# A change to a kernel

A Trainium2 kernel in raw Bass. Each change is traced through the code before it is run; then its result is given, and at the end why.

## The inputs

From the reference program:

~~~python
D_MODEL = 2048
BATCH = 1
SEQ = 256
DEPTH = 2
CHUNK = 64
Q_BLOCK = 128
HEAD_DIM = 128
N_HEADS = D_MODEL // HEAD_DIM
H_SB = N_HEADS // 3
H_FOX = N_HEADS // 3
H_DIFF = N_HEADS - H_SB - H_FOX
MIX_WIDTH = N_HEADS * HEAD_DIM
DIFF_HALF = HEAD_DIM // 2
N_IN = 3 * MIX_WIDTH + H_FOX
N_EXPERTS = 16
N_GROUPS = 4
EXPERTS_PER_GROUP = N_EXPERTS // N_GROUPS
TOP_K = 2
D_EXPERT = D_MODEL // 4
EPS = 1e-6
kernel_name = 'hybrid_diff_sb_fox_groupmoe_trunk'
_drawn_inputs = setup_inputs
def setup_inputs(seed: int = 0) -> dict:
    key = jax.random.key(seed)
    ks = jax.random.split(key, 24)
    f32 = jnp.float32
    nrm = lambda k, shape, sc: jax.random.normal(k, shape, f32) * sc
    gain = lambda k, shape: 1.0 + 0.02 * jax.random.normal(k, shape, f32)
    res_scale = (2.0 * DEPTH) ** -0.5
    return {
        'x': jax.random.normal(ks[0], (BATCH, SEQ, D_MODEL), f32),
        'attn_norm': gain(ks[1], (DEPTH, D_MODEL)),
        'w_in': nrm(ks[2], (DEPTH, D_MODEL, N_IN), D_MODEL ** -0.5),
        'b_forget': jax.random.uniform(ks[3], (DEPTH, H_FOX), f32, 1.0, 6.0),
        'qnorm_diff': gain(ks[4], (DEPTH, DIFF_HALF)),
        'knorm_diff': gain(ks[5], (DEPTH, DIFF_HALF)),
        'lam_q1': nrm(ks[6], (DEPTH, DIFF_HALF), 0.1),
        'lam_k1': nrm(ks[7], (DEPTH, DIFF_HALF), 0.1),
        'lam_q2': nrm(ks[8], (DEPTH, DIFF_HALF), 0.1),
        'lam_k2': nrm(ks[9], (DEPTH, DIFF_HALF), 0.1),
        'subln_diff': gain(ks[10], (DEPTH, HEAD_DIM)),
        'onorm_sb': gain(ks[11], (DEPTH, HEAD_DIM)),
        'qnorm_fox': gain(ks[12], (DEPTH, HEAD_DIM)),
        'knorm_fox': gain(ks[13], (DEPTH, HEAD_DIM)),
        'onorm_fox': gain(ks[14], (DEPTH, HEAD_DIM)),
        'w_out': nrm(ks[15], (DEPTH, MIX_WIDTH, D_MODEL), MIX_WIDTH ** -0.5 * res_scale),
        'ffn_norm': gain(ks[16], (DEPTH, D_MODEL)),
        'w_router': nrm(ks[17], (D_MODEL, N_EXPERTS), D_MODEL ** -0.5),
        'router_bias': nrm(ks[18], (N_EXPERTS,), 0.01),
        'w_gate': nrm(ks[19], (DEPTH, N_EXPERTS, D_MODEL, D_EXPERT), D_MODEL ** -0.5),
        'w_up': nrm(ks[20], (DEPTH, N_EXPERTS, D_MODEL, D_EXPERT), D_MODEL ** -0.5),
        'w_down': nrm(ks[21], (DEPTH, N_EXPERTS, D_EXPERT, D_MODEL), D_EXPERT ** -0.5 * res_scale),
    }
def setup_inputs(seed=0):
    import zlib
    import numpy as np
    out = dict(_drawn_inputs(seed))
    spreads = {}
    factors = {}
    for name, (base, spread) in spreads.items():
        noise = np.random.default_rng([zlib.crc32(name.encode()), seed]).standard_normal(out[name].shape)
        drawn = base * np.exp(spread * noise) if base else spread * noise
        out[name] = jnp.asarray(drawn.astype(out[name].dtype))
    for name, factor in factors.items():
        out[name] = (out[name] * factor).astype(out[name].dtype)
    return out
~~~

## The kernel

This version passes the check below. Parts that the changes do not touch are left out, as marked.

~~~python
from contextlib import ExitStack, contextmanager
import numpy as np
import concourse.bass as bass
from concourse import mybir
F32 = mybir.dt.float32
F32R = mybir.dt.float32r
I32 = mybir.dt.int32
U32 = mybir.dt.uint32
ALU = mybir.AluOpType
ACT = mybir.ActivationFunctionType
AX = mybir.AxisListType.X
P = 128
D, SEQ, DEPTH = 2048, 256, 2
NT = SEQ // P
NC = D // P
HD = 128
NH = D // HD
HB = HC = NH // 3
HA = NH - HB - HC
WIN = 3 * D
FPAD = HC + 1
NE, NG, F = 16, 4, D // 4
EG = NE // NG
EPS = 1e-6
SLOTS = P
BIG = 1e30
NOWHERE = 1048576.0
# ... lines 28 to 33 stand in the diff
NBLOCKS = (IN_UNITS + OUT_UNITS) // 4
RAW = 4
CUT = 4
QA, KA, VA = 0, HA * HD, 2 * HA * HD
QB, KB, VB = 3 * HA * HD, (3 * HA + HB) * HD, (3 * HA + 2 * HB) * HD
QC = 3 * (HA + HB) * HD
KC, VC = QC + HC * HD, QC + 2 * HC * HD
HEADS = [(g, i) for i in range(HA) for g in "abc" if i < {"a": HA, "b": HB, "c": HC}[g]]
QKV = {"a": (QA, KA, VA), "b": (QB, KB, VB), "c": (QC, KC, VC)}
MIX = {"a": 0, "b": HA, "c": HA + HB}
HALVES_A = 4 * HA
NORMS = HALVES_A + 2 * HC
SPAN = P + SEQ
# ... lines 47 to 55 left out
_at = 0
for _name, _n in (("ident", P), ("before", P), ("ones", P), ("before2", P), ("upto", P), ("after", P),
                  ("ndist", SPAN), ("causal", P), ("slot", P), ("token", NT), ("gcode", NT * NG),
                  ("ecode", NT * NE), ("rbias", NE)):
# ... lines 60 to 65 stand in the diff
    def put(name, v):
        t[:, CN[name][0]:CN[name][1]] = v
    put("ident", i == j)
    put("before", i < j)
# ... lines 70 to 73 left out
    q = np.concatenate([np.broadcast_to(i, (P, P)), np.broadcast_to(i + P, (P, SEQ))], 1)
    k = np.concatenate([np.arange(P), np.arange(SEQ)])[None, :]
# ... lines 76 to 99 left out
class Tally:
    def __init__(self, e, sems, start=None, counted=()):
# ... lines 102 to 110 left out
    def due(self, k, n=1):
        e = self.e
        self.n[k] = self.n.get(k, 0) + n
        if k in self.reg:
            if k not in self.base:
                self.base[k] = e.snap(self.reg[k])
            value = self.base[k] + self.n[k]
        else:
            a, b = FIXED[k]
            value = self.start.get(k, 0) + self.n[k] + self.layer * a
            if b:
                if "rounds" not in self.base:
                    self.base["rounds"] = e.snap(self.rounds)
                value = value + self.base["rounds"] * b
        return value
    def fence(self):
        self.e.sem_inc(self.sems["fence"], 1)
    def by(self, k, n):
        return self.due(k, n - self.n.get(k, 0))
    def ahead(self, k, n):
        value = self.due(k, n)
        self.n[k] -= n
        return value
# ... lines 134 to 140 left out
    def loop(self, cm):
        self.fence()
        self.settle()
        fixed = {k: n for k, n in self.n.items() if k not in self.reg}
        with cm as i:
            self.base.clear()
            yield i
            self.settle()
            now = {k: n for k, n in self.n.items() if k not in self.reg}
            assert all(n == fixed.get(k, 0) for k, n in now.items()), (fixed, now)
# ... lines 151 to 161 left out
    def one_round(self):
        e = self.e
        go = e.alloc_register("go")
        self.fence()
        e.reg_mov(go, 1)
        self.settle()
        with self.loop(e.While(lambda: e.snap(go))):
            before = dict(self.n)
            yield
            e.wait_ge(self.sems["again_ready"], self.due("again_ready"))
            self.fence()
            e.reg_mov(go, e.value_load(self.again, min_val=0, max_val=1))
            if self.tells:
                e.sem_inc(self.sems["again_read"], 1)
            for k in self.n:
                if k not in self.reg:
                    assert self.n[k] - before.get(k, 0) in (0, FIXED[k][1]), (k, self.n[k])
                    self.n[k] = before.get(k, 0)
            e.reg_add(self.rounds, self.rounds, 1)
def trunk(nc, x_in, in_units, forget_w, out_units, expert_units, norms, small_in, const_in, router_in,
          rows_dram, picks_dram, out):
    with ExitStack() as ctx:
# ... lines 184 to 187 left out
        bank = [ctx.enter_context(nc.psum_tensor(f"bank{i}", [P, COLS], F32)) for i in range(8)]
        x = sb("x", [P, NT, D])
        xh = sb("xh", [P, NC, SEQ], F32R)
        xl = sb("xl", [P, NC, SEQ], F32R)
        proj = sb("proj", [P, NT, WIN])
# ... lines 193 to 195 left out
        wh = sb("wh", [P, CUT, HALF], F32R)
        wl = sb("wl", [P, CUT, HALF], F32R)
# ... lines 198 to 201 left out
        actTh = sb("actTh", [P, F // P, SLOTS], F32R)
        actTl = sb("actTl", [P, F // P, SLOTS], F32R)
# ... lines 204 to 219 left out
        def table(at, width, form=None, **sizes):
# ... lines 221 to 226 left out
        slots = table(480, 4 * NE, "p (n k) -> p n k", k=4)
# ... lines 228 to 233 left out
        ident, after, upto = cst("ident"), cst("after"), cst("upto")
        before, ones = cst("before"), cst("ones")
# ... lines 236 to 240 left out
        gathered = [spare[:, b * D:(b + 1) * D] for b in range(2)]
        expert_out = [spare[:, (2 + b) * D:(3 + b) * D] for b in range(2)]
        picked = gathered + expert_out
        act_tmp = spare[:, 4 * D:4 * D + F]
        act_rec = spare[:, 4 * D + F:4 * D + 2 * F]
# ... lines 246 to 252 stand in the diff
        for i in range(2):
            S[f"gather_landed{i}"] = sem(f"gather_landed{i}")
            S[f"scattered{i}"] = sem(f"scattered{i}")
        def tally(e, start=None, counted=(), tells=True):
            t = Tally(e, S, start, counted)
# ... lines 258 to 261 left out
        def _(e):
# ... lines 263 to 267 left out
            def load(units, at):
                for j in range(RAW):
                    e.wait_ge(S["lo_ready"], t_.due("lo_ready", 2))
# ... lines 271 to 280 left out
            e.wait_ge(S["x_ready"], NT * (2 * DEPTH + 1))
# ... lines 282 to 285 left out
        def _(e):
            t_ = tally(e, start={"out_ready": 1},
                       counted=("xt_banked", "out_ready", "scattered0", "scattered1"))
            with t_.layers() as layer:
# ... lines 290 to 305 left out
                def gather(k):
                    e.indirect_dma_start(gathered[k % 2], None, rows_dram[:, :],
                                         bass.IndirectOffsetOnAxis(ap=tok_at[:, k % NE, :], axis=0),
                                         bounds_check=SEQ - 1, oob_is_err=False)\
                        .then_inc(S[f"gather_landed{k % 2}"], 16)
                def scatter(k):
                    e.wait_ge(S["out_ready"], t_.due("out_ready"))
                    t_.fence()
                    e.indirect_dma_start(picks_dram[:, :],
                                         bass.IndirectOffsetOnAxis(ap=put_at[:, k, :], axis=0),
                                         expert_out[k % 2], None,
                                         bounds_check=2 * SEQ - 1, oob_is_err=False)\
                        .then_inc(S[f"scattered{k % 2}"], 16)
                def freed(k):
                    e.wait_ge(S[f"scattered{k % 2}"], t_.due(f"scattered{k % 2}", 16))
                    t_.fence()
                    e.sem_inc(S["out_free"], 1)
                with t_.one_round():
                    e.wait_ge(S["tables_ready"], t_.due("tables_ready"))
# ... lines 325 to 343 stand in the diff
        @block.scalar
        def _(e):
            act_ = nc.scalar.activation
            t_ = tally(e, start={"block_out": 2}, counted=(
                "cut_free", "raw_landed0", "raw_landed1", "raw_landed2", "raw_landed3",
                "xt_banked", "act_banked", "out_free", "act_done"))
            def cut(h):
                if h % 2 == 0:
                    e.wait_ge(S[f"raw_landed{h // 2 % RAW}"], t_.due(f"raw_landed{h // 2 % RAW}", 16))
                e.wait_ge(S["cut_free"], t_.due("cut_free"))
                act_(wh[:, h % CUT, :], raw[:, h // 2 % RAW, h % 2 * HALF:(h % 2 + 1) * HALF], ACT.Copy)\
                    .then_inc(S["hi_ready"], 1)
            def root(n):
                e.wait_ge(S["log_ready"], t_.due("log_ready"))
                act_(stat[:, 1, :, 0:n], stat[:, 0, :, 0:n], ACT.Ln).then_inc(S["act_done"], 1)
                e.wait_ge(S["act_done"], t_.due("act_done"))
                act_(stat[:, 1, :, 0:n], stat[:, 1, :, 0:n], ACT.Exp, scale=-0.5).then_inc(S["root_ready"], 1)
            def norm_rows():
# ... lines 362 to 364 left out
                for g in range(NC // 2):
                    e.wait_ge(S["t_banked"], t_.due("t_banked"))
                    act_(xh[:, 2 * g:2 * g + 2, :], bank[4 + g % 4][:, :].rearrange("p (c n) -> p c n", c=2),
                         ACT.Copy).then_inc(S["t_hi"], 1)
            e.wait_ge(S["start_landed"], 32)
            act_(rth[:, :, :], router_raw, ACT.Copy).then_inc(S["router_ready"], 1)
            e.wait_ge(S["router_ready"], 2)
            e.wait_ge(S["x_landed"], 16 * NT)
            with t_.layers():
# ... lines 374 to 376 left out
                act_(fch[:, :, :], fcr[:, :, :], ACT.Copy).then_inc(S["f_hi"], 1)
                e.wait_ge(S["lam_dots"], t_.due("lam_dots"))
                act_(lam[:, 0:2], lam[:, 0:2], ACT.Exp).then_inc(S["lam_exp"], 1)
                e.wait_ge(S["f_ready"], t_.due("f_ready"))
                act_(logf[:, 1, :, :], logf[:, 1, :, :], ACT.Exp).then_inc(S["act_done"], 1)
                e.wait_ge(S["act_done"], t_.due("act_done"))
                act_(logf[:, 1, :, :], logf[:, 1, :, :], ACT.Ln, bias=1.0).then_inc(S["f_log"], 1)
# ... lines 384 to 386 left out
                e.wait_ge(S["block_out"], t_.due("block_out", IN_UNITS // 4))
# ... lines 388 to 399 left out
                act_(ndcT[:, :], bank[6][0:HC, 0:SEQ], ACT.Copy, scale=-1.0).then_inc(S["dT_ready"], 1)
                def query(i):
                    g, _ = HEADS[i]
                    e.wait_ge(S["q_banked"], t_.by("q_banked", i + 1))
                    scale = {"a": sml("gqa"), "b": float(HD) ** -0.5, "c": sml("gqc")}[g]
                    act_(qkT[:, i % 2, 0, :], bank[4][:, 0:SEQ], ACT.Copy, scale=scale)\
                        .then_inc(S["qT_ready"], 1)
                def scores(i):
                    g, _ = HEADS[i]
                    b = i % 2
                    if g == "b":
# ... lines 411 to 413 left out
                        act_(score[:, b, 0, :], bank[2 * b][:, 0:SPAN], ACT.Copy).then_inc(S["z_ready"], 1)
                        e.wait_ge(S["nabs_ready"], t_.due("nabs_ready"))
                        act_(score[:, b, 1, :], score[:, b, 1, :], ACT.Exp).then_inc(S["act_done"], 1)
# ... lines 417 to 428 left out
                def turned(i):
                    g, _ = HEADS[i]
                    b = i % 2
                    if g == "b":
                        e.wait_ge(S["sum_ready"], t_.due("sum_ready"))
                        act_(score[:, b, 1, :], score[:, b, 1, :], ACT.Exp).then_inc(S["a_ready"], 1)
                        return
                    e.wait_ge(S["m_banked"], t_.by("m_banked", i + 1))
                    act_(wT[:, b, :], bank[6][:, 0:SPAN], ACT.Copy).then_inc(S["wT_ready"], 1)
                def output(i):
# ... lines 439 to 442 left out
                    at = (MIX[g] + h) * HD
                    for t in range(NT):
                        scale = soft[:, i % 3, 3, 2 * t:2 * t + 1] if g == "c" else 1.0
                        last = act_(rows[:, t, at:at + HD], bank[7][:, t * HD:(t + 1) * HD], ACT.Copy,
                                    scale=scale)
# ... lines 448 to 459 left out
                for t in range(NT):
                    act_(proj[:, t, 0:D], rows[:, t, :], ACT.Square).then_inc(S["sq_ready"], 1)
                root(NH)
                for g in range(NC // 2):
                    e.wait_ge(S["t_banked"], t_.due("t_banked"))
                    for c in (2 * g, 2 * g + 1):
                        gain = sml("goa" if c < HA else "gob" if c < HA + HB else "goc")
                        last = act_(xh[:, c, :], bank[4 + g % 4][:, c % 2 * SEQ:(c % 2 + 1) * SEQ], ACT.Copy,
                                    scale=gain)
                    last.then_inc(S["t_hi"], 1)
                with t_.loop(e.Fori(0, OUT_UNITS // RAW)):
                    for h in range(2 * RAW):
                        cut(h)
                e.wait_ge(S["x_ready"], t_.due("x_ready", NT))
                norm_rows()
# ... lines 475 to 517 stand in the diff
                mm(out, xh[:, at, tok], rl, start=False, stop=False)
                return mm(out, xl[:, at, tok], rh, start=False, stop=stop)
            def turn_rows():
                for g in range(NC // 2):
                    if g >= 4:
                        e.wait_ge(S["t_lo"], t_.due("t_lo"))
                    for c in range(2):
                        for t in range(NT):
                            at = (2 * c + t) * P
                            last = e.transpose(bank[4 + g % 4][:, at:at + P],
# ... lines 528 to 530 left out
            def blocks():
                for b in range(2):
                    e.wait_ge(S["block_out"], t_.due("block_out"))
                    for h in range(2 * RAW):
                        e.wait_ge(S["lo_ready"], t_.due("lo_ready"))
# ... lines 536 to 541 left out
                        last.then_inc(S["cut_free"], 1)
            def turn(i):
                g, h = HEADS[i]
                for k, done in enumerate(("q_banked", "k_banked")):
                    at = QKV[g][k] + h * HD
# ... lines 547 to 589 left out
            def output(i):
                g, h = HEADS[i]
                b = i % 2
                at = QKV[g][2] + h * HD
# ... lines 594 to 597 left out
                if i:
                    e.wait_ge(S["o_ready"], t_.due("o_ready"))
                mm(bank[7][:, 0:HD], wT[:, b, 0:P], proj[:, 0, at:at + HD], start=True, stop=True)
                for u in range(NT):
# ... lines 602 to 646 stand in the diff
            with t_.layers():
                e.wait_ge(S["rows_ready"], t_.due("rows_ready", NT))
                turn_rows()
                e.wait_ge(S["f_lo"], t_.due("f_lo"))
                for t in range(NT):
                    for c in range(NC):
                        last = three(bank[4][:, t * 8:t * 8 + FPAD], c, slice(t * P, (t + 1) * P),
                                     fch[:, c, :], fcl[:, c, :], c == 0, c == NC - 1)
                last.then_inc(S["f_banked"], 1)
                with t_.loop(e.Fori(0, IN_UNITS // RAW // 2)):
# ... lines 657 to 696 left out
                for t in range(NT):
                    last = mm(bank[5][:, NT * NE:(NT + 1) * NE], ones, route[:, 7, t, :],
                              start=(t == 0), stop=(t == NT - 1))
                last.then_inc(S["rank_banked"], 1)
                with t_.one_round():
                    for k in range(NE):
                        e.wait_ge(S["chosen_ready"], t_.due("chosen_ready"))
                        for t in range(NT):
                            last = mm(bank[6][:, 4 * k:4 * k + 4], chosen[:, k % 2, t, :], info[:, t, k, :],
# ... lines 706 to 721 stand in the diff
                                wh[:, h % CUT, :].bitcast(F32), ALU.subtract).then_inc(S["lo_ready"], 1)
            def blocks(n, empty):
                def one(behind):
                    for h in range(2 * RAW):
                        cut(h)
# ... lines 727 to 729 left out
                with t_.loop(e.Fori(0, n // 2 - 1)) as i:
# ... lines 731 to 733 left out
                e.wait_ge(S["cut_free"], t_.due("cut_free", 2 * RAW * n))
                empty(n - 1, 1)
                e.wait_ge(S["block_out"], t_.due("block_out", n))
            def refine(n, scale):
# ... lines 738 to 743 left out
                v.tensor_tensor(r, y, y, ALU.mult).then_inc(S["dve_done"], 1)
                e.wait_ge(S["dve_done"], t_.due("dve_done"))
                v.tensor_tensor(r, r, ms, ALU.mult).then_inc(S["dve_done"], 1)
                e.wait_ge(S["dve_done"], t_.due("dve_done"))
                v.tensor_scalar(r, r, -0.5, 1.5, ALU.mult, ALU.add).then_inc(S["dve_done"], 1)
                e.wait_ge(S["dve_done"], t_.due("dve_done"))
                v.tensor_tensor(r, r, y, ALU.mult).then_inc(S["dve_done"], 1)
                e.wait_ge(S["dve_done"], t_.due("dve_done"))
            def norm_rows():
# ... lines 753 to 764 left out
                for g in range(NC // 2):
                    e.wait_ge(S["t_hi"], t_.due("t_hi"))
                    k = slice(2 * g, 2 * g + 2)
                    v.tensor_tensor(xl[:, k, :], bank[4 + g % 4][:, :].rearrange("p (c n) -> p c n", c=2),
                                    xh[:, k, :].bitcast(F32), ALU.subtract).then_inc(S["t_lo"], 1)
# ... lines 770 to 779 left out
            e.sem_inc(S["lo_ready"], 2 * RAW)
            e.sem_inc(S["block_out"], 2)
            e.sem_inc(S["x_ready"], NT)
            e.sem_inc(S["again_read"], 4)
            e.sem_inc(S["out_ready"], 1)
            e.sem_inc(S["out_free"], 2)
            with t_.layers():
# ... lines 787 to 796 left out
                for k in range(2):
                    ins = v.tensor_tensor_reduce(out=scratch, in0=vec[:, 2 * k, :], in1=vec[:, 2 * k + 1, :],
                                                 scale=1.0, scalar=0.0, op0=ALU.mult, op1=ALU.add,
# ... lines 800 to 805 left out
                v.tensor_tensor(lam[:, 2:3], lam[:, 0:1], lam[:, 1:2], ALU.subtract).then_inc(S["dve_done"], 1)
# ... lines 807 to 810 left out
                for t in range(NT):
                    ins = v.tensor_tensor(logf[:, 0, t, :], bank[4][:, t * 8:t * 8 + HC], sml("bf"), ALU.add)
# ... lines 813 to 832 left out
                for t in range(NT):
                    e.wait_ge(S["sq_ready"], t_.due("sq_ready"))
                    ins = v.tensor_reduce(stat[:, 0, t, HALVES_A:NORMS],
# ... lines 836 to 840 left out
                for t in range(NT):
                    scaled_heads(proj[:, t, 0:HALVES_A * 64], stat[:, 2, t, 0:HALVES_A], HALVES_A)
                    ins = scaled_heads(proj[:, t, QC:QC + 2 * HC * HD], stat[:, 2, t, HALVES_A:NORMS], 2 * HC)
# ... lines 844 to 850 left out
                def scores(i):
# ... lines 852 to 864 left out
                        v.tensor_tensor(z, w, z, ALU.subtract).then_inc(S["dve_done"], 1)
# ... lines 866 to 872 left out
                    if g == "a":
                        slope = 2.0 ** (-8.0 * (h + 1) / HA)
                        for k in range(2):
                            ins = v.scalar_tensor_tensor(out=score[:, b, k, :], in0=cst("ndist"), scalar=slope,
                                                         in1=bank[2 * b + k][:, 0:SPAN], op0=ALU.mult, op1=ALU.add)
                    else:
# ... lines 879 to 882 left out
                        ins = v.scalar_tensor_tensor(out=s[:, 2 * P:SPAN], in0=lg[:, 2 * P:SPAN],
# ... lines 884 to 887 left out
                    for t, r in enumerate(ROWS):
                        ins = v.tensor_reduce(soft[:, m, 0, 2 * t:2 * t + ns], score[:, b, 0:ns, r], AX, ALU.max)
# ... lines 890 to 903 left out
                    for t, r in enumerate(ROWS):
                        ins = v.tensor_scalar(score[:, b, 1, r], score[:, b, 1, r],
# ... lines 906 to 908 left out
                    for t, r in enumerate(ROWS):
                        ins = v.scalar_tensor_tensor(out=score[:, b, 0, r], in0=score[:, b, 0, r],
# ... lines 911 to 935 left out
                for t in range(NT):
                    e.wait_ge(S["sq_ready"], t_.due("sq_ready"))
                    ins = v.tensor_reduce(stat[:, 0, t, 0:NH],
# ... lines 939 to 953 left out
                def to_x(j, b):
# ... lines 955 to 957 left out
                    last.then_inc(S["block_out"], 1)
# ... lines 959 to 966 left out
                v.tensor_scalar(R(0), R(0), 1.0, None, ALU.add).then_inc(S["dve_done"], 1)
                e.wait_ge(S["dve_done"], t_.due("dve_done"))
                v.reciprocal(R(0), R(0)).then_inc(S["dve_done"], 1)
# ... lines 970 to 976 left out
                v.tensor_tensor(pairs[:, :, 5:6], m[:, :, 2:3], m[:, :, 3:4], ALU.add).then_inc(S["dve_done"], 1)
                e.wait_ge(S["dve_done"], t_.due("dve_done"))
                v.tensor_reduce(few[:, 0, :], pairs[:, :, :], AX, ALU.max).then_inc(S["dve_done"], 1)
                e.wait_ge(S["dve_done"], t_.due("dve_done"))
                by = lambda k: few[:, k, :].rearrange("p (t g) -> p t g", t=NT)
                v.tensor_reduce(few[:, 1, 0:NT], by(0), AX, ALU.max).then_inc(S["dve_done"], 1)
                e.wait_ge(S["dve_done"], t_.due("dve_done"))
                v.tensor_tensor(by(2), by(0), over(few[:, 1, 0:NT], NG), ALU.is_ge).then_inc(S["dve_done"], 1)
                e.wait_ge(S["dve_done"], t_.due("dve_done"))
                v.tensor_tensor(few[:, 2, :], few[:, 2, :], cst("gcode"), ALU.mult).then_inc(S["dve_done"], 1)
                e.wait_ge(S["dve_done"], t_.due("dve_done"))
                v.tensor_reduce(few[:, 3, 0:NT], by(2), AX, ALU.max).then_inc(S["dve_done"], 1)
                e.wait_ge(S["dve_done"], t_.due("dve_done"))
                v.tensor_tensor(by(2), by(2), over(few[:, 3, 0:NT], NG), ALU.is_equal).then_inc(S["dve_done"], 1)
                e.wait_ge(S["dve_done"], t_.due("dve_done"))
                v.tensor_scalar(few[:, 2, :], few[:, 2, :], BIG, -BIG, ALU.mult, ALU.add).then_inc(S["dve_done"], 1)
                e.wait_ge(S["dve_done"], t_.due("dve_done"))
                v.tensor_tensor(G(2), G(1), over(few[:, 2, :], EG), ALU.add).then_inc(S["dve_done"], 1)
                e.wait_ge(S["dve_done"], t_.due("dve_done"))
                ecode = cst("ecode").rearrange("p (t n) -> p t n", t=NT)
                for k in (4, 5):
                    v.tensor_reduce(few[:, 4, 0:NT], R(2), AX, ALU.max).then_inc(S["dve_done"], 1)
                    e.wait_ge(S["dve_done"], t_.due("dve_done"))
                    v.tensor_tensor(R(3), R(2), over(few[:, 4, 0:NT], NE), ALU.is_ge).then_inc(S["dve_done"], 1)
                    e.wait_ge(S["dve_done"], t_.due("dve_done"))
                    v.tensor_tensor(R(3), R(3), ecode, ALU.mult).then_inc(S["dve_done"], 1)
                    e.wait_ge(S["dve_done"], t_.due("dve_done"))
                    v.tensor_reduce(few[:, 5, 0:NT], R(3), AX, ALU.max).then_inc(S["dve_done"], 1)
                    e.wait_ge(S["dve_done"], t_.due("dve_done"))
                    v.tensor_tensor(R(k), R(3), over(few[:, 5, 0:NT], NE), ALU.is_equal).then_inc(S["dve_done"], 1)
                    e.wait_ge(S["dve_done"], t_.due("dve_done"))
                    if k == 4:
                        v.scalar_tensor_tensor(out=R(2), in0=R(4), scalar=-2.0 * BIG, in1=R(2),
                                               op0=ALU.mult, op1=ALU.add).then_inc(S["dve_done"], 1)
# ... lines 1011 to 1013 left out
                v.tensor_tensor(R(6), R(0), R(7), ALU.mult).then_inc(S["dve_done"], 1)
                e.wait_ge(S["dve_done"], t_.due("dve_done"))
                v.tensor_reduce(few[:, 4, 0:NT], R(6), AX, ALU.add).then_inc(S["dve_done"], 1)
                e.wait_ge(S["dve_done"], t_.due("dve_done"))
                v.reciprocal(few[:, 5, 0:NT], few[:, 4, 0:NT]).then_inc(S["dve_done"], 1)
# ... lines 1019 to 1021 left out
                v.scalar_tensor_tensor(out=info[:, :, :, 1], in0=R(5), scalar=float(SEQ), in1=token,
                                       op0=ALU.mult, op1=ALU.add)
                v.tensor_copy(info[:, :, :, 3], token)
                v.tensor_tensor(info[:, :, :, 2], R(6), over(few[:, 5, 0:NT], NE), ALU.mult)\
# ... lines 1026 to 1028 left out
                v.scalar_tensor_tensor(out=R(3),
                                       in0=bank[5][:, 0:NT * NE].rearrange("p (t n) -> p t n", t=NT),
                                       scalar=1.0, in1=R(7), op0=ALU.add, op1=ALU.mult).then_inc(S["dve_done"], 1)
                e.wait_ge(S["dve_done"], t_.due("dve_done"))
# ... lines 1033 to 1063 stand in the diff
                    e.wait_ge(S["dve_done"], t_.due("dve_done"))
                    v.tensor_reduce(more[0:1, 0:1], left[0:1, :], AX, ALU.max).then_inc(S["dve_done"], 1)
                    e.wait_ge(S["dve_done"], t_.due("dve_done"))
                    v.tensor_scalar(again[0:1, 0:1], more[0:1, 0:1], 0.0, None, ALU.is_gt)\
# ... lines 1068 to 1076 left out
                    v.tensor_copy(slots[:, :, :], bank[6][:, 0:4 * NE].rearrange("p (n k) -> p n k", k=4))\
                        .then_inc(S["dve_done"], 1)
                    e.wait_ge(S["dve_done"], t_.due("dve_done"))
                    v.tensor_scalar(pick[:, 0, :], slots[:, :, 0], 0.0, NOWHERE, ALU.is_equal, ALU.mult)\
                        .then_inc(S["dve_done"], 1)
                    e.wait_ge(S["dve_done"], t_.due("dve_done"))
                    for k, at in ((0, tok_at), (1, put_at)):
                        v.scalar_tensor_tensor(out=at[:, :, 0], in0=slots[:, :, k], scalar=-1.0,
# ... lines 1085 to 1094 stand in the diff
                        ins = v.tensor_tensor(x[:, t, :], x[:, t, :], picked[k * NT + t], ALU.add)
                    ins.then_inc(S["dve_done"], 1)
                    e.wait_ge(S["dve_done"], t_.due("dve_done"))
                e.sem_inc(S["x_ready"], NT)
_INS = ("x", "in_units", "forget_w", "out_units", "expert_units", "norms", "small", "const", "router")
def kernel(x, attn_norm, w_in, b_forget, qnorm_diff, knorm_diff, lam_q1, lam_k1, lam_q2, lam_k2,
           subln_diff, onorm_sb, qnorm_fox, knorm_fox, onorm_fox, w_out, ffn_norm,
           w_router, router_bias, w_gate, w_up, w_down):
    import math
    import concourse.bacc as bacc
    from concourse.bass_utils import run_bass_kernel_spmd as run
    x, w_in, w_out, w_gate, w_up, w_down = (np.asarray(a) for a in (x, w_in, w_out, w_gate, w_up, w_down))
    w_router = np.asarray(w_router)
    def by_columns(w):
# ... lines 1109 to 1115 stand in the diff
    def put(name, a):
        small[:, :, SM[name][0]:SM[name][1]] = a
    for name, a, times in (("gqa", qnorm_diff, 2), ("gka", knorm_diff, 2), ("gqc", qnorm_fox, 1),
                           ("gkc", knorm_fox, 1), ("goa", subln_diff, 1), ("gob", onorm_sb, 1),
                           ("goc", onorm_fox, 1)):
        put(name, np.tile(np.asarray(a), (1, times))[:, :, None])
    put("bf", np.asarray(b_forget)[:, None, :])
    put("lam", np.concatenate([np.asarray(a) for a in (lam_q1, lam_k1, lam_q2, lam_k2)], 1)[:, None, :])
    init = np.array([0.8 - 0.6 * math.exp(-0.3 * k) for k in range(DEPTH)])
# ... lines 1125 to 1143 left out
~~~

## The check

Each version is built for the chip and then run in the instruction-level simulator with its race detector on. The run must end, and the outputs must be finite and agree with the reference within bounds. A version can fail by a data race, a semaphore race, a deadlock, NaN or inf, wrong values, a read of memory that it has not written, or a refusal by the build. The simulator fills memory that was never written with NaN and refuses most reads of bytes that still belong to an earlier tile.

## Change 1, to the kernel above

~~~diff
--- before.py
+++ after.py
@@ -28,6 +28,7 @@
 COLS = 512
 UNIT = 4 * COLS
 HALF = UNIT // 2
+PART = 2 * D * F // (P * UNIT)
 IN_UNITS = WIN * D // (P * UNIT)
 OUT_UNITS = D * D // (P * UNIT)
 EXP_UNITS = 3 * D * F // (P * UNIT)
@@ -60,6 +61,12 @@
     CN[_name] = (_at, _at + _n)
     _at += _n
 CONST = _at
+TURN = {False: {PART + 1: 0, PART + 3: 1, PART + 5: 2, PART + 7: 3}, True: {1: 0, 3: 1, 5: 2, 7: 3}}
+TURNED = {f: {h + CUT + 1: g for h, g in at.items()} for f, at in TURN.items()}
+SILU = PART + CUT - 1
+GATED = CUT - 1
+ACT_TURN = GATED + 1
+STORE = {2 * PART + CUT - 1: 0, 2 * PART + CUT + 1: 1, 2 * PART + CUT + 2: 2, 2 * PART + CUT + 3: 3}
 def shape_constants():
     t = np.zeros((P, CONST), np.float32)
     i, j = np.arange(P)[:, None], np.arange(P)[None, :]
@@ -246,7 +253,7 @@
         act = spare[:, 4 * D + 2 * F:4 * D + 3 * F]
         S = {n: sem(n) for n in (
             "start_landed x_landed out_stored router_ready hi_ready lo_ready cut_free block_out "
-            "xt_banked xt_hi xt_lo sig_exp act_ready act_banked act_hi act_lo out_ready out_free "
+            "xt_banked xt_hi xt_lo sig_exp act_ready act_banked act_hi act_lo silu_ready out_ready out_free "
             "act_done dve_done fence").split() + [k for k in FIXED if k not in ("cut_free", "block_out")]}
         for i in range(RAW):
             S[f"raw_landed{i}"] = sem(f"raw_landed{i}")
@@ -325,19 +332,16 @@
                     t_.fence()
                     gather(0)
                     gather(1)
-                    for k in range(NE):
-                        e.wait_ge(S["xt_banked"], t_.due("xt_banked", 4))
-                        t_.fence()
-                        if k + 2 <= NE:
+                    for k in range(NE + 2):
+                        if k < NE:
+                            e.wait_ge(S["xt_banked"], t_.due("xt_banked", 4))
+                            t_.fence()
+                        if k + 2 < NE:
                             gather(k + 2)
-                        if k >= 1:
-                            if k >= 2:
-                                freed(k - 2)
-                            scatter(k - 1)
-                    e.wait_ge(S["xt_banked"], t_.due("xt_banked", 4))
-                    t_.fence()
-                    freed(NE - 2)
-                    scatter(NE - 1)
+                        if k >= 3:
+                            freed(k - 3)
+                        if k >= 2:
+                            scatter(k - 2)
                     freed(NE - 1)
                 for k in range(2 * NT):
                     e.dma_start(picked[k], picks_dram[k * P:(k + 1) * P, :]).then_inc(S["picks_landed"], 16)
@@ -475,43 +479,52 @@
                 e.wait_ge(S["r_banked"], t_.due("r_banked"))
                 act_(route[:, 0, :, :], bank[4][:, 0:NT * NE].rearrange("p (t n) -> p t n", t=NT), ACT.Exp,
                      scale=-1.0).then_inc(S["r_exp"], 1)
-                def rows_hi(b):
+                def rows_hi(b, g):
+                    e.wait_ge(S["xt_banked"], t_.due("xt_banked"))
+                    act_(xh[:, 4 * g:4 * g + 4, b * P:(b + 1) * P],
+                         bank[6 + g % 2][:, :].rearrange("p (c n) -> p c n", c=4), ACT.Copy)\
+                        .then_inc(S["xt_hi"], 1)
+                def act_hi():
+                    e.wait_ge(S["act_banked"], t_.due("act_banked"))
+                    act_(actTh[:, :, :], bank[6][:, :].rearrange("p (c n) -> p c n", c=4), ACT.Copy)\
+                        .then_inc(S["act_hi"], 1)
+                def store(b, k):
+                    if k == 0:
+                        e.wait_ge(S["out_free"], t_.due("out_free"))
+                    ins = act_(expert_out[b][:, k * COLS:(k + 1) * COLS], bank[2 + k][:, :], ACT.Copy)
+                    if k == 3:
+                        ins.then_inc(S["out_ready"], 1)
+                def step(b, first=False, last=False):
+                    for h in range((2 if first else 3) * PART):
+                        cut(h)
+                        if h == PART and not first:
+                            act_hi()
+                        if h == SILU:
+                            act_(act_tmp, bank[0][:, :], ACT.Exp, scale=-1.0).then_inc(S["sig_exp"], 1)
+                        if h in TURNED[first] and not last:
+                            rows_hi(1 - b, TURNED[first][h])
+                        if h in STORE and not first:
+                            store(1 - b, STORE[h])
+                with t_.one_round():
                     for g in range(4):
-                        e.wait_ge(S["xt_banked"], t_.due("xt_banked"))
-                        act_(xh[:, 4 * g:4 * g + 4, b * P:(b + 1) * P],
-                             bank[6 + g % 2][:, :].rearrange("p (c n) -> p c n", c=4), ACT.Copy)\
-                            .then_inc(S["xt_hi"], 1)
-                def store(b):
-                    e.wait_ge(S["out_free"], t_.due("out_free"))
+                        rows_hi(0, g)
+                    step(0, first=True)
+                    with t_.loop(e.Fori(0, NE // 2 - 1)):
+                        step(1)
+                        step(0)
+                    step(1, last=True)
+                    for h in range(PART):
+                        cut(h)
+                        if h == GATED:
+                            act_hi()
+                    e.wait_ge(S["cut_free"], t_.ahead("cut_free", CUT))
                     for k in range(4):
-                        last = act_(expert_out[b][:, k * COLS:(k + 1) * COLS], bank[2 + k][:, :], ACT.Copy)
-                    last.then_inc(S["out_ready"], 1)
-                def expert(b, first=False):
-                    for h in range(2 * EXP_UNITS):
-                        cut(h)
-                        if h == 3 and not first:
-                            store(1 - b)
-                        if h == 11:
-                            act_(act_tmp, bank[0][:, :], ACT.Exp, scale=-1.0).then_inc(S["sig_exp"], 1)
-                            rows_hi(1 - b)
-                        if h == 19:
-                            e.wait_ge(S["act_banked"], t_.due("act_banked"))
-                            act_(actTh[:, :, :], bank[6][:, :].rearrange("p (c n) -> p c n", c=4), ACT.Copy)\
-                                .then_inc(S["act_hi"], 1)
-                with t_.one_round():
-                    rows_hi(0)
-                    expert(0, first=True)
-                    expert(1)
-                    with t_.loop(e.Fori(0, NE // 2 - 1)):
-                        expert(0)
-                        expert(1)
-                    e.wait_ge(S["cut_free"], t_.ahead("cut_free", CUT))
-                    store(1)
+                        store(1, k)
         @block.tensor
         def _(e):
             mm = nc.tensor.matmul
             t_ = tally(e, start={"lo_ready": 2 * RAW},
-                       counted=("lo_ready", "block_out", "xt_lo", "act_ready", "act_lo", "out_ready",
+                       counted=("lo_ready", "block_out", "xt_lo", "act_ready", "act_lo", "out_ready", "silu_ready",
                                 "gather_landed0", "gather_landed1"))
             def three(out, at, tok, rh, rl, start, stop):
                 mm(out, xh[:, at, tok], rh, start=start, stop=False)
@@ -602,45 +615,55 @@
                     last = mm(bank[7][:, HD:2 * HD], wT[:, b, (1 + u) * P:(2 + u) * P],
                               proj[:, u, at:at + HD], start=(u == 0), stop=(u == 1))
                 last.then_inc(S["o_banked"], 1)
-            def turn_gathered(b):
-                e.wait_ge(S[f"gather_landed{b}"], t_.due(f"gather_landed{b}", 16))
-                for g in range(4):
-                    if g >= 2:
-                        e.wait_ge(S["xt_lo"], t_.due("xt_lo"))
-                    for c in range(4):
-                        at = (4 * g + c) * P
-                        last = e.transpose(bank[6 + g % 2][:, c * P:(c + 1) * P],
-                                           gathered[b][:, at:at + P], ident)
-                    last.then_inc(S["xt_banked"], 1)
-            def expert(b):
-                tok = slice(b * P, (b + 1) * P)
-                for m in range(2):
-                    for h in range(8):
-                        e.wait_ge(S["lo_ready"], t_.due("lo_ready"))
-                        for c in range(2):
-                            k = slice(c * COLS, (c + 1) * COLS)
-                            last = three(bank[m][:, :], 2 * h + c, tok, wh[:, h % CUT, k],
-                                         wl[:, h % CUT, k], h + c == 0, h == 7 and c == 1)
-                        last.then_inc(S["cut_free"], 1)
-                    if m == 0:
-                        turn_gathered(1 - b)
+            def turn_gathered(b, g):
+                if g == 0:
+                    e.wait_ge(S[f"gather_landed{b}"], t_.due(f"gather_landed{b}", 16))
+                if g >= 2:
+                    e.wait_ge(S["xt_lo"], t_.due("xt_lo"))
+                for c in range(4):
+                    at = (4 * g + c) * P
+                    last = e.transpose(bank[6 + g % 2][:, c * P:(c + 1) * P], gathered[b][:, at:at + P], ident)
+                last.then_inc(S["xt_banked"], 1)
+            def turn_act():
                 e.wait_ge(S["act_ready"], t_.due("act_ready"))
-                e.wait_ge(S["xt_lo"], t_.due("xt_lo", 2))
                 for k in range(F // P):
                     last = e.transpose(bank[6][:, k * P:(k + 1) * P], act[:, k * P:(k + 1) * P], ident)
                 last.then_inc(S["act_banked"], 1)
-                e.wait_ge(S["out_ready"], t_.due("out_ready"))
-                e.wait_ge(S["act_lo"], t_.due("act_lo"))
-                for h in range(8):
-                    e.wait_ge(S["lo_ready"], t_.due("lo_ready"))
-                    k = h // 2
-                    for c in range(2):
-                        r = slice(c * COLS, (c + 1) * COLS)
-                        o = bank[2 + 2 * (h % 2) + c][:, :]
-                        mm(o, actTh[:, k, :], wh[:, h % CUT, r], start=(k == 0), stop=False)
-                        mm(o, actTh[:, k, :], wl[:, h % CUT, r], start=False, stop=False)
-                        last = mm(o, actTl[:, k, :], wh[:, h % CUT, r], start=False, stop=(k == 3))
-                    last.then_inc(S["cut_free"], 1)
+            def up_half(b, m, h):
+                e.wait_ge(S["lo_ready"], t_.due("lo_ready"))
+                for c in range(2):
+                    k = slice(c * COLS, (c + 1) * COLS)
+                    last = three(bank[m][:, :], 2 * h + c, slice(b * P, (b + 1) * P), wh[:, h % CUT, k],
+                                 wl[:, h % CUT, k], h + c == 0, h == PART - 1 and c == 1)
+                last.then_inc(S["cut_free"], 1)
+            def down_half(h):
+                if h == 0:
+                    e.wait_ge(S["out_ready"], t_.due("out_ready"))
+                    e.wait_ge(S["act_lo"], t_.due("act_lo"))
+                e.wait_ge(S["lo_ready"], t_.due("lo_ready"))
+                k = h // 2
+                for c in range(2):
+                    r = slice(c * COLS, (c + 1) * COLS)
+                    o = bank[2 + 2 * (h % 2) + c][:, :]
+                    mm(o, actTh[:, k, :], wh[:, h % CUT, r], start=(k == 0), stop=False)
+                    mm(o, actTh[:, k, :], wl[:, h % CUT, r], start=False, stop=False)
+                    last = mm(o, actTl[:, k, :], wh[:, h % CUT, r], start=False, stop=(k == 3))
+                last.then_inc(S["cut_free"], 1)
+            def step(b, first=False, last=False):
+                e.wait_ge(S["xt_lo"], t_.due("xt_lo", 2))
+                if not first:
+                    e.wait_ge(S["silu_ready"], t_.due("silu_ready"))
+                for h in range((2 if first else 3) * PART):
+                    if h < PART:
+                        up_half(b, 0, h)
+                    elif h < 2 * PART and not first:
+                        down_half(h - PART)
+                    else:
+                        up_half(b, 1, h % PART)
+                    if h == ACT_TURN and not first:
+                        turn_act()
+                    if h in TURN[first] and not last:
+                        turn_gathered(1 - b, TURN[first][h])
             e.sem_inc(S["cut_free"], CUT)
             e.wait_ge(S["start_landed"], 32)
             e.wait_ge(S["router_ready"], 2)
@@ -706,16 +729,22 @@
                                       start=(t == 0), stop=(t == NT - 1))
                         last.then_inc(S["slot_banked"], 1)
                     e.wait_ge(S["tables_ready"], t_.due("tables_ready"))
-                    turn_gathered(0)
-                    e.wait_ge(S["xt_lo"], t_.due("xt_lo", 2))
-                    with t_.loop(e.Fori(0, NE // 2)):
-                        expert(0)
-                        expert(1)
+                    for g in range(4):
+                        turn_gathered(0, g)
+                    step(0, first=True)
+                    with t_.loop(e.Fori(0, NE // 2 - 1)):
+                        step(1)
+                        step(0)
+                    step(1, last=True)
+                    e.wait_ge(S["silu_ready"], t_.due("silu_ready"))
+                    turn_act()
+                    for h in range(PART):
+                        down_half(h)
         @block.vector
         def _(e):
             v = nc.vector
             t_ = tally(e, start={"cut_free": CUT, "block_out": 2}, tells=False,
-                       counted=("hi_ready", "xt_hi", "sig_exp", "act_hi", "act_banked", "dve_done"))
+                       counted=("hi_ready", "silu_ready", "xt_hi", "sig_exp", "act_hi", "act_banked", "dve_done"))
             def cut(h):
                 e.wait_ge(S["hi_ready"], t_.due("hi_ready"))
                 v.tensor_tensor(wl[:, h % CUT, :], raw[:, h // 2 % RAW, h % 2 * HALF:(h % 2 + 1) * HALF],
@@ -1033,31 +1062,41 @@
                 v.tensor_copy(left[:, :], bank[5][:, NT * NE:(NT + 1) * NE])
                 v.tensor_scalar(R(3), R(3), -1.0, None, ALU.add).then_inc(S["dve_done"], 1)
                 e.wait_ge(S["dve_done"], t_.due("dve_done"))
-                def rows_lo(b):
-                    for g in range(4):
-                        e.wait_ge(S["xt_hi"], t_.due("xt_hi"))
-                        k, n = slice(4 * g, 4 * g + 4), slice(b * P, (b + 1) * P)
-                        v.tensor_tensor(xl[:, k, n], bank[6 + g % 2][:, :].rearrange("p (c n) -> p c n", c=4),
-                                        xh[:, k, n].bitcast(F32), ALU.subtract).then_inc(S["xt_lo"], 1)
-                def expert(b, k):
-                    for h in range(2 * EXP_UNITS):
+                def rows_lo(b, g):
+                    e.wait_ge(S["xt_hi"], t_.due("xt_hi"))
+                    k, n = slice(4 * g, 4 * g + 4), slice(b * P, (b + 1) * P)
+                    v.tensor_tensor(xl[:, k, n], bank[6 + g % 2][:, :].rearrange("p (c n) -> p c n", c=4),
+                                    xh[:, k, n].bitcast(F32), ALU.subtract).then_inc(S["xt_lo"], 1)
+                def gated(k):
+                    e.wait_ge(S["silu_ready"], t_.due("silu_ready"))
+                    v.scalar_tensor_tensor(out=act, in0=act_tmp, scalar=slots[:, bass.ds(k, 1), 2:3]
+                                           .rearrange("p a b -> p (a b)"), in1=bank[1][:, :],
+                                           op0=ALU.mult, op1=ALU.mult).then_inc(S["act_ready"], 1)
+                def act_lo():
+                    e.wait_ge(S["act_hi"], t_.due("act_hi"))
+                    v.tensor_tensor(actTl[:, :, :], bank[6][:, :].rearrange("p (c n) -> p c n", c=4),
+                                    actTh[:, :, :].bitcast(F32), ALU.subtract).then_inc(S["act_lo"], 1)
+                def step(b, k, first=False, last=False):
+                    for h in range((2 if first else 3) * PART):
                         cut(h)
-                        if h == 11:
+                        if h == GATED and not first:
+                            gated(k - 1)
+                        if h == PART and not first:
+                            act_lo()
+                        if h == SILU + 1:
                             e.wait_ge(S["sig_exp"], t_.due("sig_exp"))
                             v.tensor_scalar(act_tmp, act_tmp, 1.0, None, ALU.add).then_inc(S["dve_done"], 1)
+                        if h == SILU + 2:
                             e.wait_ge(S["dve_done"], t_.due("dve_done"))
-                            v.reciprocal(act_rec, act_tmp).then_inc(S["dve_done"], 1)
+                            v.reciprocal(act_rec[:, 0:F // 2], act_tmp[:, 0:F // 2])
+                        if h == SILU + 3:
+                            v.reciprocal(act_rec[:, F // 2:F], act_tmp[:, F // 2:F]).then_inc(S["dve_done"], 1)
+                        if h == SILU + 4:
                             e.wait_ge(S["dve_done"], t_.due("dve_done"))
-                            v.tensor_tensor(act_tmp, bank[0][:, :], act_rec, ALU.mult).then_inc(S["dve_done"], 1)
-                            e.wait_ge(S["dve_done"], t_.due("dve_done"))
-                            rows_lo(1 - b)
-                        if h == 19:
-                            v.scalar_tensor_tensor(out=act, in0=act_tmp, scalar=slots[:, bass.ds(k, 1), 2:3]
-                                                   .rearrange("p a b -> p (a b)"), in1=bank[1][:, :],
-                                                   op0=ALU.mult, op1=ALU.mult).then_inc(S["act_ready"], 1)
-                            e.wait_ge(S["act_hi"], t_.due("act_hi"))
-                            v.tensor_tensor(actTl[:, :, :], bank[6][:, :].rearrange("p (c n) -> p c n", c=4),
-                                            actTh[:, :, :].bitcast(F32), ALU.subtract).then_inc(S["act_lo"], 1)
+                            v.tensor_tensor(act_tmp, bank[0][:, :], act_rec, ALU.mult)\
+                                .then_inc(S["silu_ready"], 1)
+                        if h in TURNED[first] and not last:
+                            rows_lo(1 - b, TURNED[first][h])
                 with t_.one_round():
                     e.wait_ge(S["again_read"], t_.due("again_read", 4))
                     v.tensor_scalar(left[:, :], left[:, :], -float(SLOTS), None, ALU.add).then_inc(S["dve_done"], 1)
@@ -1085,10 +1124,18 @@
                                                in1=pick[:, 0, :], op0=ALU.add, op1=ALU.add)
                     v.tensor_scalar(R(3), R(3), -float(SLOTS), None, ALU.add).then_inc(S["tables_ready"], 1)
                     e.wait_ge(S["tables_ready"], t_.due("tables_ready"))
-                    rows_lo(0)
-                    with t_.loop(e.Fori(0, NE // 2)) as i:
-                        expert(0, i * 2)
-                        expert(1, i * 2 + 1)
+                    for g in range(4):
+                        rows_lo(0, g)
+                    step(0, 0, first=True)
+                    with t_.loop(e.Fori(0, NE // 2 - 1)) as i:
+                        step(1, i * 2 + 1)
+                        step(0, i * 2 + 2)
+                    step(1, NE - 1, last=True)
+                    for h in range(PART):
+                        cut(h)
+                        if h == GATED:
+                            gated(NE - 1)
+                            act_lo()
                 e.wait_ge(S["picks_landed"], t_.due("picks_landed", 32 * NT))
                 for k in range(2):
                     for t in range(NT):
@@ -1109,7 +1156,11 @@
         lead, n = w.shape[:-2], w.shape[-1] // COLS
         w = w.reshape(-1, D // (4 * P), 4, P, n, COLS)
         return np.ascontiguousarray(w.transpose(0, 4, 1, 3, 2, 5)).reshape(*lead, n * (D // (4 * P)), P, UNIT)
-    experts = np.concatenate([by_columns(w_gate), by_columns(w_up), w_down.reshape(DEPTH, NE, F // P, P, UNIT)], 2)
+    gate, up, down = by_columns(w_gate), by_columns(w_up), w_down.reshape(DEPTH, NE, F // P, P, UNIT)
+    order = [gate[:, 0], up[:, 0]]
+    for k in range(1, NE):
+        order += [gate[:, k], down[:, k - 1], up[:, k]]
+    experts = np.concatenate(order + [down[:, NE - 1]], 1)
     forget = w_in[:, :, WIN:].reshape(DEPTH, NC, P, HC).transpose(0, 2, 1, 3)
     forget = np.concatenate([forget, np.zeros((DEPTH, P, NC, FPAD - HC), np.float32)], 3)
     small = np.zeros((DEPTH, P, SMALL), np.float32)
~~~

### Trace

1. Hunks in order.
 - Constants: `PART` = 2·2048·512/(128·2048) = 8 halves per matrix. `TURN` non-first {9,11,13,15}, first {1,3,5,7}; `TURNED` adds 5: {14,16,18,20} and {6,8,10,12}. `SILU` 11, `GATED` 3, `ACT_TURN` 4, `STORE` {19,21,22,23}.
 - New semaphore `silu_ready`.
 - GpSimd: 16 gathers, scatter two trips behind, freed three behind.
 - Scalar: expert split into `step`: cuts, `act_hi`, Exp, `rows_hi`, `store` pieces (banks 0, 2-5, 6, 7).
 - Tensor: order becomes gate k, down k-1, up k; transposes spread out.
 - Vector: `gated`, `act_lo`, silu pieces, `rows_lo` on the same clock.
 - Host: weight units reordered.

2. Weight stream. Host order is gate0, up0, then gate k, down k-1, up k, then down15: 4 units (8 halves) each, 192 units in all, as before. Tensor's first step takes 16 halves (gate, up), the 7×2 loop steps and the last step take 24 each (gate, down, up), and the tail takes 8. 16+15·24+8 = 384 = 16·24. Every piece is a multiple of 8 halves, so `h % CUT` and `h // 2 % RAW` continue the same ring. The flattening of `experts` and the loader's indexing are left out; the total and unit shape agree.

3. The cut clock. Scalar's `cut(h)` waits `cut_free`; with the seed of 4 it passes once tensor half h-4 is done. Tensor MATMULs complete in program order according to the Trainium skill's TensorE page, so a half's increment covers what stands before it. Everything placed at h in Scalar or Vector therefore follows tensor half h-4; Vector gets this through `hi_ready`.

4. Bank 0. Gate ends at tensor half 7; Exp stands after `cut(11)`, exactly half 7. In the first step gate is also halves 0..7, so the same holds. Vector's last read is at h=15 with `silu_ready`. May tensor overwrite bank 0 at the next gate? Each non-first step begins with the `silu_ready` wait, and after the last step another stands before `turn_act()`. Counts per round: 16 increments, tensor 15+1 waits, Vector `gated` 15+1 waits.

5. Bank 1. Vector's `gated(k - 1)` follows `cut(3)`, hence the previous step's last half (-1), so the up sums are complete. Tensor rewrites bank 1 at h=16, after `turn_act` at h=4 waited `act_ready`. The first step rewrites it at h=8: the previous round's tail waited for act_ready of expert 15.

6. `act_tmp`: Scalar's Exp at h=11 overwrites what `gated` read at h=3. Does anything order them? gated → `act_ready` → tensor's wait after half 4 → half 7's `cut_free` → `cut(11)`. That chain closes it.

7. The silu pieces. At h=12 Vector waits `sig_exp` and adds 1; at 13 it waits `dve_done` and takes the first reciprocal half, with no increment; at 14 the second half increments; at 15 it waits and multiplies. Could the first half still be unfinished? The Vector queue is strict FIFO in the skill's account, and an instruction, `cut(13)`, plus a semaphore wait on a later reciprocal come before the read. Two `dve_done` increments match two waits. 15 < 16, so the first step also finishes.

8. Bank 6 is shared by `turn_act` and gather turns g=0,2.
 - At step start tensor waits the remaining two `xt_lo`, so rows_lo g=2 has left bank 6 and g=3 bank 7.
 - `turn_act` writes after h=4. `act_hi` after Scalar `cut(8)` and `act_lo` after Vector `cut(8)` read it.
 - `down_half(0)` at h=8 waits `act_lo`; turn g=0 comes at h=9.
 - Turn g=2 at h=13 waits the first xt_lo; g=3 at h=15 the second.
 In the first step turns at 1,3,5,7 have the same waits. In the tail, the last step turned nothing and bank 6 was released by its act_lo.

9. Circular waits, non-first step. Tensor stops after h=4 for `act_ready`; Vector needs `cut(3)`, needing half -1: open. Tensor at h=8 needs act_lo; Scalar's `cut(8)` needs half 4, already done, and act_banked is issued. At h=13 tensor needs rows g=0, after `cut(14)`, needing half 10: done. At h=15 it needs g=1, after `cut(16)`, needing half 12. Next step start needs g=3, after `cut(20)`, needing half 16. First step: h=5 needs `cut(6)` (half 2), h=7 needs `cut(8)` (half 4). Tail: `act_hi` after `cut(3)`, gated and act_lo after Vector `cut(3)`, all before half 0 of down. No ring found.

10. xh/xl slot 1-b is rewritten from h=14 (half 10 done), when its readers in the previous step have ended; in the first step the earliest is h=6 (half 2 done). actTh/actTl are rewritten at h=8, after the previous step's down halves.

11. Output. Store piece 0 follows `cut(19)`, so half 15, the last down half, is complete in banks 2-5. Piece 3 at h=23 increments `out_ready`. Next `down_half(0)` waits it: with the seed of 1, the n-th wait needs n-1 stores. Parity: `store(1 - b, …)` in step(b) stores expert k-1; the tail stores expert 15 to buffer 1.

12. GpSimd trips. k=0: xt_banked 4, gather 2. k=2: gather 4, scatter 0. k=3: gather 5, freed 0, scatter 1. k=13: gather 15, freed 10, scatter 11. k=15: no gather, freed 12, scatter 13. k=17: freed 14, scatter 15; then freed 15. Sixteen of each.
 Does store lack a buffer? Store k-1 in step k needs freed k-3; trip k gives it after turn k in step k-1 and before waiting for store k-2. Open. Gather k+2 into `gathered[k % 2]` comes after all four turns of expert k. Only one scatter of a parity is in flight.

13. Row counts per round: xt_banked 64 produced, 64 waited by Scalar and by GpSimd; xt_hi 64; xt_lo 16·2 in turns plus 16·2 at steps = 64; gather_landed 8 per parity. The removed seventeenth turn's waits go with its gather. The `picks_dram` loads into gathered and expert_out follow the last xt_banked wait and both freed waits.

14. Loop bookkeeping. Every key waited inside the Fori loops is in that engine's `counted`; `silu_ready` was added for tensor and vector, so the `fixed` assertion holds. `slots[:, bass.ds(k, 1), 2:3]` gets 2i and 2i+1, at most 13 in the loop, then 14 and 15. Operands of `gated` keep one PSUM tensor. One more counting register on two engines is needed; the allocation lines are left out, and the Trainium skill does not say the limit.

15. Weighing. No unmatched count, missing release or ring appeared. The riskiest new access is the Exp write into `act_tmp` at h=11 against `gated`'s read at h=3; tensor's `act_ready` wait before half 5 closes it. Bank 6 between activation and gather turns is closed by the `act_lo` wait. The forecast is that this version passes; the remainder is the left-out loader and register code.

Verdict before the run: it passes the check (chance of passing: 87 in 100).

### Result

The version passed the check.

## Why change 1 passed

A near version failed with a data race:

~~~text
RaceCondition: Single-core race (core 0)
READ(proj) without proper synchronization with prior op WRITE(proj) which is DVE instruction #499, but this READ is only synchronized with DVE instructions through #498.
Prior Instruction I-6036 : DVE TensorTensor wait:S[dve_done]>=R[DVE_tmp_6033] out=[dt.float32@proj_set+8192:[[12288, 128], [1, 512]]] in=[dt.float32@bank0_set:[[512, 128], [1, 512]], dt.float32@proj_set+8704:[[12288, 128], [1, 512]]] op=AluOpType.mult  update:S[silu_ready]++1
[cut]
~~~

From that version to this one:

~~~diff
--- before.py
+++ after.py
@@ -516,5 +516,5 @@
                     for h in range(PART):
                         cut(h)
-                        if h == 0:
+                        if h == GATED:
                             act_hi()
                     e.wait_ge(S["cut_free"], t_.ahead("cut_free", CUT))
@@ -745,5 +745,5 @@
             v = nc.vector
             t_ = tally(e, start={"cut_free": CUT, "block_out": 2}, tells=False,
-                       counted=("hi_ready", "xt_hi", "sig_exp", "act_hi", "act_banked", "dve_done"))
+                       counted=("hi_ready", "silu_ready", "xt_hi", "sig_exp", "act_hi", "act_banked", "dve_done"))
             def cut(h):
                 e.wait_ge(S["hi_ready"], t_.due("hi_ready"))
@@ -1069,4 +1069,5 @@
                                     xh[:, k, n].bitcast(F32), ALU.subtract).then_inc(S["xt_lo"], 1)
                 def gated(k):
+                    e.wait_ge(S["silu_ready"], t_.due("silu_ready"))
                     v.scalar_tensor_tensor(out=act, in0=act_tmp, scalar=slots[:, bass.ds(k, 1), 2:3]
                                            .rearrange("p a b -> p (a b)"), in1=bank[1][:, :],
@@ -1131,8 +1132,8 @@
                         step(0, i * 2 + 2)
                     step(1, NE - 1, last=True)
-                    gated(NE - 1)
                     for h in range(PART):
                         cut(h)
-                        if h == 0:
+                        if h == GATED:
+                            gated(NE - 1)
                             act_lo()
                 e.wait_ge(S["picks_landed"], t_.due("picks_landed", 32 * NT))
~~~

The easiest place to break is `act_tmp` between two Vector instructions. `step` writes it at h=15 with `v.tensor_tensor(act_tmp, bank[0][:, :], act_rec, ALU.mult)`, and `gated` reads it at h=3 of the next step. Both stand on one queue, yet the Trainium skill's VectorE page says the DRAIN does not make a same-engine read-after-write safe; a semaphore is one of the remedies it names, and the check's race detector wants the order shown. The line that supplies the semaphore is `e.wait_ge(S["silu_ready"], t_.due("silu_ready"))` in `gated`, with `silu_ready` added to `counted` because the wait runs inside a loop.

The near version lacks both. Its message names the prior write, I-6036, a multiply of `bank0` that updates `silu_ready`, and says the read is ordered only through #498. The reader is cut off; the printed code leaves only `gated` in the step after `first=True`, since every other step has eight more cuts behind its multiply. There the multiply follows `cut(15)`, the step's last cut. The next `cut(3)` waits on a chain through tensor half 15, which needed only `cut(15)`'s `lo_ready`; that fits #498, one short of #499. Tensor's own `silu_ready` wait comes before its half 0, whose `cut_free` reaches Vector only at `cut(4)`, too late for h=3.

The calls moved in the tail are a separate repair. Where the near version had `gated(NE - 1)`, after the last step's `cut(23)`, nothing yet waited for tensor halves 20 to 23, which complete bank 1. Once it follows the tail's `cut(3)`, `act_hi()` has to follow Scalar's `cut(3)` too, or Scalar and Vector would wait for each other.

On a chip. No chip run of this version is shown, and a pass in the simulator leaves that open.

The trace in hindsight. The forecast was right. Step 4 came nearest the deciding line: it counted `gated`'s `silu_ready` waits (15+1 against 16 increments) but used them for the balance, not for the read of `act_tmp` after the multiply. Steps 6 and 15 took up only the opposite hazard, the Exp overwrite.

Step 7 is false in "an instruction, `cut(13)`": `cut(13)` precedes the first reciprocal half. Between that half and the multiply stand `cut(14)`, the second half and `cut(15)`, and in the loop steps also `rows_lo(1 - b, 0)`.

Steps 2 and 14 set aside the left-out loader and register code; the pass settles both doubts for the simulator.

To carry over. When one Vector chain is spread over a pipelined loop, check each read of an earlier Vector result for its own semaphore wait, at the shortened first step too, where fewer later instructions order it through other engines.
